# A change to a kernel

A Trainium2 kernel in Tile for eight cores. Each change is traced through the code before it is run; then its result is given, and at the end why.

## The inputs

From the reference program:

~~~python
D_MODEL = 1024
BATCH = 1
SEQ = 2048
DEPTH = 1
N_MIXERS = 2
MEM_LEN = 256
GDN_HEADS = 8
GDN_HEAD_DIM = D_MODEL // GDN_HEADS
GDN_WIDTH = GDN_HEADS * GDN_HEAD_DIM
CONV_WIDTH = 4
CHUNK = 64
DIFF_HEADS = 8
DIFF_HEAD_DIM = D_MODEL // (2 * DIFF_HEADS)
DIFF_WIDTH = 2 * DIFF_HEADS * DIFF_HEAD_DIM
Q_BLOCK = 128
MEM_HEADS = 4
MEM_HEAD_DIM = 128
MEM_WIDTH = MEM_HEADS * MEM_HEAD_DIM
D_FF = 4 * D_MODEL
ALPHA = (2.0 * DEPTH) ** 0.25
BETA_INIT = (8.0 * DEPTH) ** -0.25
LN_EPS = 1e-5
RMS_EPS = 1e-6
GDN_IN = 4 * GDN_WIDTH + 2 * GDN_HEADS + MEM_WIDTH
DIFF_IN = 3 * DIFF_WIDTH + MEM_WIDTH
GDN_CAT = GDN_WIDTH + MEM_WIDTH
DIFF_CAT = DIFF_WIDTH + MEM_WIDTH
kernel_name = 'hybrid_gdn_diffattn_memxattn_deepnorm'
_drawn_inputs = setup_float32
def setup_float32(seed: int = 0) -> dict:
    key = jax.random.key(0)
    ks = iter(jax.random.split(key, 40))
    nrm = lambda shape, s: jax.random.normal(next(ks), shape, jnp.float32) * s
    gain = lambda n: 1.0 + nrm((n,), 0.02)
    bias = lambda n: nrm((n,), 0.02)
    d = D_MODEL
    inp = {}
    inp['x'] = nrm((BATCH, SEQ, d), 1.0)
    inp['mem'] = nrm((BATCH, MEM_LEN, d), 1.0)
    inp['mem_ln_g'] = gain(d)
    inp['mem_ln_b'] = bias(d)
    inp['w_mem_kv'] = nrm((d, 2 * MEM_WIDTH), d ** -0.5)
    inp['l0_w_in'] = nrm((d, GDN_IN), d ** -0.5)
    inp['l0_conv_w'] = nrm((CONV_WIDTH, 3 * GDN_WIDTH), CONV_WIDTH ** -0.5)
    inp['l0_a_log'] = jnp.log(jax.random.uniform(next(ks), (GDN_HEADS,), jnp.float32, 1.0, 16.0))
    dt = jnp.exp(jax.random.uniform(next(ks), (GDN_HEADS,), jnp.float32, math.log(1e-3), math.log(1e-1)))
    inp['l0_dt_bias'] = dt + jnp.log(-jnp.expm1(-dt))
    inp['l0_gate_norm_w'] = gain(GDN_HEAD_DIM)
    inp['l0_w_out'] = nrm((GDN_CAT, d), GDN_CAT ** -0.5 * BETA_INIT)
    inp['l0_ln1_g'] = gain(d)
    inp['l0_ln1_b'] = bias(d)
    inp['l0_w_ff1'] = nrm((d, D_FF), d ** -0.5)
    inp['l0_w_ff2'] = nrm((D_FF, d), D_FF ** -0.5 * BETA_INIT)
    inp['l0_ln2_g'] = gain(d)
    inp['l0_ln2_b'] = bias(d)
    inp['l1_w_in'] = nrm((d, DIFF_IN), d ** -0.5)
    inp['l1_lambda_q1'] = nrm((DIFF_HEAD_DIM,), 0.1)
    inp['l1_lambda_k1'] = nrm((DIFF_HEAD_DIM,), 0.1)
    inp['l1_lambda_q2'] = nrm((DIFF_HEAD_DIM,), 0.1)
    inp['l1_lambda_k2'] = nrm((DIFF_HEAD_DIM,), 0.1)
    inp['l1_subln_w'] = gain(2 * DIFF_HEAD_DIM)
    inp['l1_w_out'] = nrm((DIFF_CAT, d), DIFF_CAT ** -0.5 * BETA_INIT)
    inp['l1_ln1_g'] = gain(d)
    inp['l1_ln1_b'] = bias(d)
    inp['l1_w_ff1'] = nrm((d, D_FF), d ** -0.5)
    inp['l1_w_ff2'] = nrm((D_FF, d), D_FF ** -0.5 * BETA_INIT)
    inp['l1_ln2_g'] = gain(d)
    inp['l1_ln2_b'] = bias(d)
    return inp
def setup_float32(seed=0):
    import zlib
    import numpy as np
    out = dict(_drawn_inputs(seed))
    spreads = {}
    factors = {'mem_ln_g': 8.0,
     'mem_ln_b': 29.39,
     'l0_gate_norm_w': 26.736,
     'l0_ln1_g': 2.709,
     'l0_ln1_b': 2.8,
     'l0_ln2_g': 8.084,
     'l0_ln2_b': 8.148}
    for name, (base, spread) in spreads.items():
        noise = np.random.default_rng([zlib.crc32(name.encode()), seed]).standard_normal(out[name].shape)
        drawn = base * np.exp(spread * noise) if base else spread * noise
        out[name] = __import__('jax').numpy.asarray(drawn.astype(out[name].dtype))
    for name, factor in factors.items():
        out[name] = (out[name] * factor).astype(out[name].dtype)
    return out
def setup_inputs():
    return {k: jnp.asarray(v).astype(jnp.bfloat16) for k, v in setup_float32(0).items()}
~~~

## The kernel

This version passes the check below.

~~~python
import numpy as np
import concourse.bass as bass
import concourse.tile as tile
from concourse import mybir
from concourse.kernels.custom_comms.mesh import (
    tile_mesh_allgather_device,
    tile_mesh_alltoall_device,
)
F32 = mybir.dt.float32
BF = mybir.dt.bfloat16
ALU = mybir.AluOpType
ACTF = mybir.ActivationFunctionType
AX = mybir.AxisListType
ALPHA = 2.0 ** 0.25
GROUPS = [list(range(8))]
def input_shard_spec():
    return {}
def _consts():
    p = np.arange(128)
    c64 = np.arange(64)
    loc = p % 64
    blk = p // 64
    c = {}
    c["ident"] = np.eye(128)
    c["gt"] = ((p[:, None] > p[None, :]) & (blk[:, None] == blk[None, :])) * 1.0
    c["le"] = ((p[:, None] <= p[None, :]) & (blk[:, None] == blk[None, :])) * 1.0
    c["blk0"] = np.repeat((blk == 0)[:, None], 128, 1) * 1.0
    c["blk1"] = np.repeat((blk == 1)[:, None], 128, 1) * 1.0
    c["le64"] = (loc[:, None] <= c64[None, :]) * 1.0
    c["lt64n"] = (loc[:, None] < c64[None, :]) * -1.0
    c["eye64"] = (loc[:, None] == c64[None, :]) * 1.0
    for s in (1, 2, 4, 8, 16, 32):
        same = (loc[:, None] // (2 * s)) == (c64[None, :] // (2 * s))
        m = same & ((loc[:, None] % (2 * s)) < s) & ((c64[None, :] % (2 * s)) >= s)
        c["lev%d" % s] = m * 1.0
    return c
F32_CONSTS = ["gt", "le", "blk0", "blk1"]
BF_CONSTS = ["le64", "lt64n", "ident", "eye64", "lev1", "lev2", "lev4", "lev8", "lev16", "lev32"]
def kernel(tc, ins, outs):
    nc = tc.nc
    V, S, P, T, SP = nc.vector, nc.scalar, nc.gpsimd, nc.tensor, nc.sync
    x = ins["x"][0]
    out = outs[0][0]
    w_in = ins["l0_w_in"].rearrange("(k p) n -> p k n", p=128)
    pid = SP.partition_id()
    from contextlib import ExitStack
    with ExitStack() as es:
        cp = es.enter_context(tc.tile_pool(name="cp", bufs=1))
        sp = es.enter_context(tc.tile_pool(name="sp", bufs=1))
        mp = es.enter_context(tc.tile_pool(name="mp", bufs=1))
        pp = es.enter_context(tc.tile_pool(name="pp", bufs=1, space=bass.MemoryType.PSUM))
        KB = 1024
        def mt_(off, shape, dt, name):
            return mp.tile(shape, dt, offset=int(off * KB), name=name)
        slots = {}
        def region(base, items):
            o = base
            for nm, kb, n in items:
                slots[nm] = [o, kb, n, 0]
                o += kb * n
            return o
        def rot(nm, shape, dt):
            s = slots[nm]
            off = s[0] + s[1] * (s[3] % s[2])
            s[3] += 1
            return mt_(off, shape, dt, nm)
        region(56, [("r0", 4, 1), ("hT", 8, 1), ("x10", 2, 1), ("x1T0", 2, 1), ("yo0", 2, 1)])
        slots["pr"] = [56, 1, 4, 0]
        region(56, [("mem", 4, 1), ("mlT", 4, 1), ("mkv", 4, 1), ("mv", 2, 1), ("mq", 2, 1), ("mine", 0.5, 1)])
        assert region(74, [("xt", 2, 4), ("xT", 8, 2), ("e", 2, 2), ("t1", 1, 4)]) <= 106
        assert region(106, [("wA", 8, 1), ("wmq", 8, 1), ("wkv", 2, 1), ("mg", 2, 1), ("mb", 2, 1), ("xoT", 4, 1), ("pre", 1.03125, 6)]) <= 138.25
        GB = 138.25
        gend = region(GB, [
            ("kdB", 2, 2), ("AB", 1, 2), ("MT", 2, 2), ("QT", 1, 2), ("vt", 1, 2),
            ("kT", 1, 2), ("qT", 1, 1), ("vT", 1, 1),
            ("gle", 1, 1), ("D", 0.5, 1), ("DnS", 0.5, 2), ("DI", 0.5, 2), ("egr", 1, 2),
            ("kd", 1, 1), ("nkg", 1, 1), ("qd", 1, 1),
            ("nL", 0.5, 1), ("AT", 0.5, 1), ("Cs", 0.5, 6), ("TT", 0.5, 2), ("TM", 0.5, 2), ("Y", 0.5, 2),
            ("t2", 1, 3), ("rl", 2, 1), ("zg", 1, 4),
        ])
        region(GB + 32, [("r1", 4, 1), ("x11", 2, 1), ("x1T1", 2, 1), ("yo1", 2, 1)])
        for h in range(2):
            slots["rel%d" % h] = [slots["yo%d" % h][0], 1, 2, 0]
        def psum(tag, bufs, cols=512, dt=F32):
            return pp.tile([128, cols], dt, tag=tag, bufs=bufs, name="ps_" + tag)
        def mmps(cols=512, dt=F32):
            return psum("mm", 2, cols, dt)
        def fps(cols=512, dt=F32):
            return psum("f", 2, cols, dt)
        def lps(cols=512, dt=F32):
            return psum("l", 2, cols, dt)
        cn = _consts()
        arr = np.concatenate([cn[k] for k in F32_CONSTS], 1).astype(np.float32)
        t32 = nc.inline_tensor(np.ascontiguousarray(arr), name="c32")
        c32 = cp.tile([128, arr.shape[1]], F32, name="c32")
        import ml_dtypes
        arrb = np.concatenate([cn[k] for k in BF_CONSTS], 1).astype(ml_dtypes.bfloat16)
        tb = nc.inline_tensor(np.ascontiguousarray(arrb), name="cbf")
        cbf = cp.tile([128, arrb.shape[1]], BF, name="cbf")
        C = {}
        o = 0
        for k in F32_CONSTS:
            C[k] = c32[:, o : o + cn[k].shape[1]]
            o += cn[k].shape[1]
        o = 0
        for k in BF_CONSTS:
            C[k] = cbf[:, o : o + cn[k].shape[1]]
            o += cn[k].shape[1]
        SP.dma_start(out=cbf[:], in_=tb[:, :])
        ident = C["ident"]
        xts = {}
        def load_x(q):
            for t in range(4):
                xx = rot("xt", [128, 1024], BF)
                i = q * 4 + t
                (SP if q or t % 2 == 0 else S).dma_start(out=xx[:], in_=x[i * 128 : (i + 1) * 128, :])
                xts[i] = xx
        load_x(0)
        wA = rot("wA", [128, 8, 512], BF)
        def load_wA(j):
            SP.dma_start(out=wA[:, :, j * 128 : (j + 1) * 128], in_=w_in[:, :, bass.ds(pid * 128 + j * 1024, 128)])
        load_wA(1)
        cw = cp.tile([128, 3, 4], BF, name="cw")
        for j in range(3):
            SP.dma_start(
                out=cw[:, j, :],
                in_=ins["l0_conv_w"][:, bass.ds(pid * 128 + j * 1024, 128)].rearrange("t c -> c t"),
            )
        wab = cp.tile([128, 8, 2], BF, name="wab")
        for j in range(2):
            SP.dma_start(out=wab[:, :, j : j + 1], in_=w_in[:, :, bass.ds(pid + 4096 + 8 * j, 1)])
        sc2 = cp.tile([128, 2], BF, name="sc2")
        SP.dma_start(out=sc2[:, 0:1], in_=ins["l0_a_log"][bass.ds(pid, 1)].partition_broadcast(128))
        SP.dma_start(out=sc2[:, 1:2], in_=ins["l0_dt_bias"][bass.ds(pid, 1)].partition_broadcast(128))
        SP.dma_start(out=c32[:], in_=t32[:, :])
        load_wA(0)
        load_wA(2)
        load_wA(3)
        gw = cp.tile([128, 1], BF, name="gw")
        SP.dma_start(out=gw[:], in_=ins["l0_gate_norm_w"].rearrange("(p o) -> p o", o=1))
        S.preload_act_table_set("natural_log_exp_and_others")
        ones_b = cp.tile([128, 128], BF, name="ones_b")
        V.memset(ones_b[:], 1.0)
        eps_ap = {}
        for i, v in enumerate((1e-6, 128e-6, 1e-5)):
            eps_ap[v] = cp.tile([128, 1], F32, tag="eps%d" % i, name="eps")
            V.memset(eps_ap[v][:], v)
        cwf = cp.tile([128, 12], F32, name="cwf")
        V.tensor_copy(cwf[:], cw[:].rearrange("p a b -> p (a b)"))
        dg = cp.tile([128, 12, 128], BF, name="dg")
        for j in (4, 5, 6, 7, 0, 1, 2, 3, 8, 9, 10, 11):
            (V if j // 4 == 1 else P).tensor_scalar(dg[:, j, :], ident, cwf[:, j : j + 1], None, ALU.mult)
        nea = cp.tile([128, 1], F32, name="nea")
        S.activation(nea[:], sc2[:, 0:1], ACTF.Exp)
        V.tensor_scalar(nea[:], nea[:], -1.0, None, ALU.mult)
        dtb = cp.tile([128, 1], F32, name="dtb")
        V.tensor_copy(dtb[:], sc2[:, 1:2])
        hgw = cp.tile([128, 1], F32, name="hgw")
        V.tensor_copy(hgw[:], gw[:])
        eye4 = C["eye64"].unsqueeze(1).broadcast_to([128, 4, 64])
        kdBs = [rot("kdB", [128, 4, 2, 128], BF) for _ in range(2)]
        ABs = [rot("AB", [128, 4, 2, 64], BF) for _ in range(2)]
        for i in range(2):
            P.memset(kdBs[i][:], 0.0)
            P.memset(ABs[i][:], 0.0)
        def fl(t):
            return t[:].rearrange("p a b -> p (a b)")
        def silu(dst, ps, scale=None):
            c = rot("t1", [128, 512], BF)
            V.tensor_scalar(c[:], ps[:], -40.0, None, ALU.max)
            e = rot("e", [128, 512], F32)
            S.activation(e[:], c[:], ACTF.Exp, scale=-1.0)
            S.activation(e[:], e[:], ACTF.Ln, bias=1.0)
            sg = rot("t1", [128, 512], BF)
            S.activation(sg[:], e[:], ACTF.Exp, scale=-1.0)
            if scale is None:
                V.tensor_tensor(dst, c[:], sg[:], ALU.mult)
            else:
                V.scalar_tensor_tensor(dst, c[:], scale, sg[:], ALU.mult, ALU.mult)
        def rsqrt2(dst, src, tmp, eps, scale=1.0):
            S.activation(tmp, src, ACTF.Ln, bias=eps_ap[eps][:], scale=scale)
            S.activation(dst, tmp, ACTF.Exp, scale=-0.5)
        pre = {}
        zgs = {}
        zparts = {}
        abs_ = {}
        def front(q):
            xT = rot("xT", [128, 8, 512], BF)
            for t in range(4):
                ps = mmps(1024, BF)
                pv = ps[:].rearrange("p (k c) -> p k c", k=8)
                for k in range(8):
                    T.transpose(pv[:, k, :], xts[q * 4 + t][:, k * 128 : (k + 1) * 128], ident)
                dst = xT[:, :, t * 128 : (t + 1) * 128]
                if t != 2:
                    V.tensor_copy(dst, pv)
                else:
                    S.copy(dst, pv)
            psab = fps(8)
            pab = psab[:].rearrange("p (t c) -> p t c", c=2)
            for t in range(4):
                for k in range(8):
                    T.matmul(pab[:, t, :], lhsT=xT[:, k, t * 128 : (t + 1) * 128], rhs=wab[:, k, :], start=(k == 0), stop=(k == 7))
            ab = sp.tile([128, 4, 2], F32, tag="ab", bufs=2, name="ab")
            V.tensor_copy(ab[:], pab)
            abs_[q] = ab
            def pj(j):
                ps = mmps()
                for k in range(8):
                    T.matmul(ps[:], lhsT=wA[:, k, j * 128 : (j + 1) * 128], rhs=xT[:, k, :], start=(k == 0), stop=(k == 7))
                return ps
            def zpart():
                ps = pj(3)
                zgs[q] = rot("zg", [128, 512], BF)
                silu(zgs[q][:], ps, hgw[:])
            zparts[q] = zpart
            for j in (1, 0, 2):
                ps = pj(j)
                if True:
                    pt = rot("pre", [128, 515], BF)
                    if q == 0:
                        P.memset(pt[:, 0:3], 0.0)
                    else:
                        P.tensor_copy(pt[:, 0:3], pre[q - 1, j][:, 512:515])
                    S.copy(pt[:, 3:], ps[:])
                    pre[q, j] = pt
        def gates(q):
            ab = abs_[q]
            def small(nm, bufs=1):
                return sp.tile([128, 4], F32, tag=nm, bufs=bufs, name=nm)
            y = small("gy")
            V.tensor_scalar(y[:], ab[:, :, 0], dtb[:], None, ALU.add)
            na = small("gna")
            V.tensor_scalar(na[:], y[:], -1.0, None, ALU.mult)
            V.tensor_tensor(na[:], na[:], y[:], ALU.min)
            e = small("ge")
            S.activation(e[:], na[:], ACTF.Exp)
            l = small("gl")
            S.activation(l[:], e[:], ACTF.Ln, bias=1.0)
            V.scalar_tensor_tensor(l[:], y[:], 0.0, l[:], ALU.max, ALU.add)
            g = small("gg", 2)
            V.tensor_scalar(g[:], l[:], nea[:], None, ALU.mult)
            tb_ = small("gtb")
            V.tensor_scalar(tb_[:], ab[:, :, 1], -40.0, None, ALU.max)
            S.activation(tb_[:], tb_[:], ACTF.Exp, scale=-1.0)
            beta = small("beta", 2)
            V.tensor_scalar(tb_[:], tb_[:], 1.0, None, ALU.add)
            V.reciprocal(beta[:], tb_[:])
            pc = fps(16)
            for i, nm in enumerate(["le", "gt", "blk0", "blk1"]):
                T.matmul(pc[:, i * 4 : (i + 1) * 4], lhsT=C[nm], rhs=g[:], start=True, stop=True)
            ec = sp.tile([128, 4, 4], F32, tag="ec", bufs=3, name="ec")
            S.activation(fl(ec), pc[:], ACTF.Exp)
            gl = rot("gle", [128, 4, 64], F32)
            P.tensor_tensor(gl[:], C["le64"].unsqueeze(1).broadcast_to([128, 4, 64]), g[:].unsqueeze(2).broadcast_to([128, 4, 64]), ALU.mult)
            pd = fps(256)
            T.matmul(pd[:], lhsT=C["gt"], rhs=fl(gl), start=True, stop=True)
            D = rot("D", [128, 4, 64], BF)
            S.activation(fl(D), pd[:], ACTF.Exp)
            Db = D
            P.tensor_tensor(Db[:], D[:], beta[:].unsqueeze(2).broadcast_to([128, 4, 64]), ALU.mult)
            DnS = rot("DnS", [128, 4, 64], BF)
            DI = rot("DI", [128, 4, 64], BF)
            P.tensor_tensor(DnS[:], Db[:], C["lt64n"].unsqueeze(1).broadcast_to([128, 4, 64]), ALU.mult)
            P.tensor_tensor(DI[:], Db[:], C["le64"].unsqueeze(1).broadcast_to([128, 4, 64]), ALU.mult)
            nkg = small("nkgc", 2)
            V.tensor_scalar(nkg[:], ec[:, 0, :], -1.0, None, ALU.mult)
            bkd = small("bkdc", 2)
            V.tensor_tensor(bkd[:], ec[:, 1, :], beta[:], ALU.mult)
            def mk_egr():
                egr = rot("egr", [128, 4, 2, 64], BF)
                pr = fps()
                for a in range(2):
                    T.matmul(pr[:, a * 256 : a * 256 + 256], lhsT=C["blk%d" % a], rhs=fl(gl), start=True, stop=True)
                S.activation(egr[:].rearrange("p t a b -> p a t b"), pr[:].rearrange("p (a t b) -> p a t b", a=2, b=64), ACTF.Exp)
                return egr
            return dict(ec=ec, mk_egr=mk_egr, DnS=DnS, DI=DI, nkg=nkg, bkd=bkd)
        GA = {}
        def gA(q):
            def conv_silu(j):
                a = rot("qT kT vT".split()[j], [128, 512], BF)
                ps = fps()
                for w in range(4):
                    T.matmul(ps[:], lhsT=dg[:, j * 4 + w, :], rhs=pre[q, j][:, w : w + 512], start=(w == 0), stop=(w == 3))
                silu(a[:], ps)
                if j < 2:
                    sq = rot("t1", [128, 512], BF)
                    (V if j else P).tensor_tensor(sq[:], a[:], a[:], ALU.mult)
                    p2 = fps()
                    T.matmul(p2[:], lhsT=ones_b[:], rhs=sq[:], start=True, stop=True)
                    rn = rot("t1", [128, 512], BF)
                    rl_ = rot("e", [128, 512], F32)
                    rsqrt2(rn[:], p2[:], rl_[:], 1e-6 if j else 128e-6, 1.0 if j else 128.0)
                    V.tensor_tensor(a[:], a[:], rn[:], ALU.mult)
                return a
            kT = conv_silu(1)
            G = gates(q)
            pK = fps(256)
            for t in range(4):
                for a in range(2):
                    cs = slice(t * 128 + a * 64, t * 128 + a * 64 + 64)
                    T.matmul(pK[a * 64 : a * 64 + 64, t * 64 : t * 64 + 64], lhsT=kT[:, cs], rhs=kT[:, cs], start=True, stop=True)
            nL = rot("nL", [128, 4, 64], BF)
            V.tensor_tensor(nL[:], pK[:].rearrange("p (a b) -> p a b", b=64), G["DnS"][:], ALU.mult)
            qT = conv_silu(0)
            pQ = fps(256)
            for t in range(4):
                for a in range(2):
                    cs = slice(t * 128 + a * 64, t * 128 + a * 64 + 64)
                    T.matmul(pQ[a * 64 : a * 64 + 64, t * 64 : t * 64 + 64], lhsT=kT[:, cs], rhs=qT[:, cs], start=True, stop=True)
            AT = rot("AT", [128, 4, 64], BF)
            V.tensor_tensor(AT[:], pQ[:].rearrange("p (a b) -> p a b", b=64), G["DI"][:], ALU.mult)
            pk = fps(512, BF)
            for t in range(4):
                T.transpose(pk[:, t * 128 : (t + 1) * 128], kT[:, t * 128 : (t + 1) * 128], ident)
            kd = rot("kd", [128, 4, 128], BF)
            nkg = rot("nkg", [128, 4, 128], BF)
            pk3 = pk[:].rearrange("p (a b) -> p a b", a=4)
            V.tensor_tensor(kd[:], pk3, G["bkd"][:].unsqueeze(2).broadcast_to([128, 4, 128]), ALU.mult)
            V.tensor_tensor(nkg[:], pk3, G["nkg"][:].unsqueeze(2).broadcast_to([128, 4, 128]), ALU.mult)
            vT = conv_silu(2)
            pv = fps(512, BF)
            for t in range(4):
                T.transpose(pv[:, t * 128 : (t + 1) * 128], vT[:, t * 128 : (t + 1) * 128], ident)
            vt = rot("vt", [128, 4, 128], BF)
            S.copy(fl(vt), pv[:])
            egr = G["mk_egr"]()
            qd = rot("qd", [128, 512], BF)
            P.tensor_tensor(qd[:], qT[:], egr[:].rearrange("p a b c -> p (a b c)"), ALU.mult)
            zparts[q]()
            GA[q] = dict(G=G, vt=vt, nL=nL, AT=AT, kd=kd, nkg=nkg, qd=qd)
        def gL(q):
            A = GA[q]
            nL, AT, kd, nkg, qd = A["nL"], A["AT"], A["kd"], A["nkg"], A["qd"]
            Cs = {}
            for s in (1, 2, 4, 8, 16, 32):
                Cs[s] = rot("Cs", [128, 4, 64], BF)
                (V if s < 4 else P).tensor_tensor(Cs[s][:], nL[:], C["lev%d" % s].unsqueeze(1).broadcast_to([128, 4, 64]), ALU.mult)
            def mm64(ps, L, R):
                for t in range(4):
                    for a in range(2):
                        r = slice(a * 64, a * 64 + 64)
                        T.matmul(ps[r, t * 64 : t * 64 + 64], lhsT=L[r, t, :], rhs=R(r, t), start=True, stop=True)
            TT = rot("TT", [128, 4, 64], BF)
            V.tensor_tensor(TT[:], Cs[1][:], eye4, ALU.add)
            pX = lps(256)
            mm64(pX, TT, lambda r, t: C["eye64"][r, :])
            TM = rot("TM", [128, 4, 64], BF)
            S.copy(fl(TM), pX[:])
            for s in (2, 4, 8, 16, 32):
                pX = lps(256)
                cT = TM
                mm64(pX, Cs[s], lambda r, t: cT[r, t, :])
                Y = rot("Y", [128, 4, 64], BF)
                V.tensor_tensor(Y[:], pX[:].rearrange("p (a b) -> p a b", b=64), eye4, ALU.add)
                pT = lps(256)
                mm64(pT, TT, lambda r, t: Y[r, t, :])
                TM2 = rot("TM", [128, 4, 64], BF)
                S.copy(fl(TM2), pT[:])
                if s < 32:
                    pT2 = lps(256)
                    cTT = TT
                    mm64(pT2, Y, lambda r, t: cTT[r, t, :])
                    TT = rot("TT", [128, 4, 64], BF)
                    V.tensor_copy(fl(TT), pT2[:])
                TM = TM2
            kdB, AB = kdBs[q % 2], ABs[q % 2]
            pf = lps()
            for t in range(4):
                for a in range(2):
                    r = slice(a * 64, a * 64 + 64)
                    T.matmul(pf[r, t * 128 : t * 128 + 128], lhsT=TM[r, t, :], rhs=kd[r, t, :], start=True, stop=True)
            pf3 = pf[:].rearrange("p (a b) -> p a b", a=4)
            S.copy(kdB[0:64, :, 0, :], pf3[0:64])
            V.tensor_copy(kdB[64:128, :, 1, :], pf3[64:128])
            pf = lps(256)
            mm64(pf, TM, lambda r, t: AT[r, t, :])
            pf3 = pf[:].rearrange("p (a b) -> p a b", a=4)
            S.copy(AB[0:64, :, 0, :], pf3[0:64])
            V.tensor_copy(AB[64:128, :, 1, :], pf3[64:128])
            MT = rot("MT", [128, 8, 128], BF)
            QT = rot("QT", [128, 8, 64], BF)
            for t in range(4):
                pm = lps(384)
                T.matmul(pm[:, 0:256], lhsT=nkg[:, t, :], rhs=kdB[:, t, :, :].rearrange("p a b -> p (a b)"), start=True, stop=True)
                T.matmul(pm[:, 256:384], lhsT=nkg[:, t, :], rhs=AB[:, t, :, :].rearrange("p a b -> p (a b)"), start=True, stop=True)
                S.copy(MT[:, 2 * t : 2 * t + 2, :].rearrange("p a b -> p (a b)"), pm[:, 0:256])
                V.tensor_tensor(QT[:, 2 * t : 2 * t + 2, :].rearrange("p a b -> p (a b)"), pm[:, 256:384], qd[:, t * 128 : t * 128 + 128], ALU.add)
            A.update(MT=MT, QT=QT, kdB=kdB, AB=AB)
        st = {"S": None}
        SB = psum("S", 1)
        oT = {}
        og = {}
        def gB(q):
            A = GA[q]
            G, vt, MT, QT, kdB, AB = A["G"], A["vt"], A["MT"], A["QT"], A["kdB"], A["AB"]
            if q % 2 == 0:
                og[q // 2] = sp.tile([128, 8, 128], BF, tag="ogt", name="ogt")
            ogt = og[q // 2]
            po = psum("o", 1)
            for i in range(8):
                t, a = i // 2, i % 2
                oc = po[:, i * 64 : i * 64 + 64]
                Sp = st["S"]
                first = Sp is None
                sl = (q * 8 + i) % 4
                pS = SB[:, sl * 128 : sl * 128 + 128]
                T.matmul(pS, lhsT=kdB[:, t, a, :], rhs=vt[:, t, :], start=True, stop=first)
                if not first:
                    T.matmul(pS, lhsT=MT[:, i, :], rhs=Sp[:], start=False, stop=True)
                Sn = sp.tile([128, 128], BF, tag="Sst", bufs=3, name="Sst")
                if first:
                    V.tensor_copy(Sn[:], pS)
                else:
                    V.scalar_tensor_tensor(Sn[:], Sp[:], G["ec"][:, 2 + a, t : t + 1], pS, ALU.mult, ALU.add)
                T.matmul(oc, lhsT=vt[:, t, :], rhs=AB[:, t, a, :], start=True, stop=first)
                if not first:
                    T.matmul(oc, lhsT=Sp[:], rhs=QT[:, i, :], start=False, stop=True)
                st["S"] = Sn
            sq = rot("t2", [128, 512], BF)
            S.activation(sq[:], po[:], ACTF.Square)
            oz = rot("t2", [128, 512], BF)
            V.tensor_tensor(oz[:], po[:], zgs[q][:], ALU.mult)
            p2 = fps()
            T.matmul(p2[:], lhsT=ones_b[:], rhs=sq[:], start=True, stop=True)
            rn = rot("t2", [128, 512], BF)
            rl_ = rot("rl", [128, 512], F32)
            rsqrt2(rn[:], p2[:], rl_[:], 1e-6, 1.0 / 128)
            n = q % 2
            V.tensor_tensor(ogt[:, n * 4 : n * 4 + 4, :].rearrange("p a b -> p (a b)"), oz[:], rn[:], ALU.mult)
            if n == 1:
                oa = sp.tile([128, 8, 128], BF, tag="oa", name="oa")
                tile_mesh_alltoall_device(tc, oa[:], ogt[:], replica_groups=GROUPS)
                oT[q // 2] = oa
        def layer_norm(r, g, b, dst):
            stt = sp.tile([128, 2, 6], F32, tag="bst", bufs=2, name="bst")
            for i in range(2):
                V.bn_stats(stt[:, i, :], r[:, i * 512 : (i + 1) * 512])
            ag = sp.tile([128, 2], F32, tag="bag", bufs=2, name="bag")
            V.bn_aggr(ag[:], stt[:].rearrange("p a b -> p (a b)"))
            rs = sp.tile([128, 1], F32, tag="brs", bufs=2, name="brs")
            rsqrt2(rs[:], ag[:, 1:2], rs[:], 1e-5)
            nm = sp.tile([128, 1], F32, tag="bnm", bufs=2, name="bnm")
            V.tensor_scalar(nm[:], ag[:, 0:1], rs[:], -1.0, ALU.mult, ALU.mult)
            for i in range(2):
                c = slice(i * 512, (i + 1) * 512)
                S.activation(dst[:, c], r[:, c], ACTF.Identity, bias=nm[:], scale=rs[:])
                V.tensor_tensor(dst[:, c], dst[:, c], g[:, c], ALU.mult)
                V.tensor_tensor(dst[:, c], dst[:, c], b[:, c], ALU.add)
        mT = {}
        M = {}
        bc = {}
        def bload(t, n):
            SP.dma_start(out=t[:], in_=ins[n][:].partition_broadcast(128))
            return t
        def load_mem():
            M["mem"] = rot("mem", [128, 2, 1024], BF)
            SP.dma_start(out=M["mem"][:], in_=ins["mem"][0].rearrange("(t p) d -> p t d", p=128))
            M["g"] = bload(rot("mg", [128, 1024], BF), "mem_ln_g")
            M["b"] = bload(rot("mb", [128, 1024], BF), "mem_ln_b")
            M["wkv"] = rot("wkv", [128, 8, 128], BF)
            SP.dma_start(out=M["wkv"][:], in_=ins["w_mem_kv"].rearrange("(k p) n -> p k n", p=128)[:, :, bass.ds(pid * 128, 128)])
            M["xo"] = []
            for h in range(2):
                t = sp.tile([128, 1024], BF, tag="xo%d" % h, name="xo")
                SP.dma_start(out=t[:], in_=x[bass.ds(pid * 128 + h * 1024, 128), :])
                M["xo"].append(t)
            M["wmq"] = rot("wmq", [128, 8, 512], BF)
            SP.dma_start(out=M["wmq"][:], in_=w_in[:, :, 4112:4624])
            for n in ["l0_ln1_g", "l0_ln1_b", "l0_ln2_g", "l0_ln2_b"]:
                bc[n] = bload(cp.tile([128, 1024], BF, tag="bc_" + n, name="bc_" + n), n)
        def memory1():
            mem = M["mem"]
            for i in range(2):
                layer_norm(mem[:, i, :], M["g"], M["b"], mem[:, i, :])
            mlT = rot("mlT", [128, 8, 256], BF)
            for i in range(2):
                ps = mmps(1024, BF)
                pv = ps[:].rearrange("p (k c) -> p k c", k=8)
                for k in range(8):
                    T.transpose(pv[:, k, :], mem[:, i, k * 128 : (k + 1) * 128], ident)
                S.copy(mlT[:, :, i * 128 : (i + 1) * 128], pv)
            ps = mmps(256)
            for k in range(8):
                T.matmul(ps[:], lhsT=M["wkv"][:, k, :], rhs=mlT[:, k, :], start=(k == 0), stop=(k == 7))
            mine = rot("mine", [128, 256], BF)
            S.copy(mine[:], ps[:])
            mkv = rot("mkv", [128, 8, 256], BF)
            tile_mesh_allgather_device(tc, mkv[:], mine[:], "R p f -> S p R f", replica_groups=GROUPS)
            M["mkv"] = mkv
        def memory2():
            mkv = M["mkv"]
            mv = rot("mv", [128, 2, 4, 128], BF)
            ps = mmps(1024, BF)
            pv = ps[:].rearrange("p (m d c) -> p m d c", m=2, d=4)
            for m in range(2):
                for d in range(4):
                    T.transpose(pv[:, m, d, :], mkv[:, 4 + d, m * 128 : (m + 1) * 128], ident)
            S.copy(mv[:].rearrange("p m d c -> p (m d c)"), ps[:])
            xoT = rot("xoT", [128, 8, 256], BF)
            for h in range(2):
                ps = mmps(1024, BF)
                pv = ps[:].rearrange("p (k c) -> p k c", k=8)
                for k in range(8):
                    T.transpose(pv[:, k, :], M["xo"][h][:, k * 128 : (k + 1) * 128], ident)
                S.copy(xoT[:, :, h * 128 : (h + 1) * 128], pv)
            mq = rot("mq", [128, 4, 256], BF)
            for d in range(0, 4, 2):
                ps = mmps(512)
                for i in range(2):
                    for k in range(8):
                        T.matmul(ps[:, i * 256 : i * 256 + 256], lhsT=M["wmq"][:, k, (d + i) * 128 : (d + i + 1) * 128], rhs=xoT[:, k, :], start=(k == 0), stop=(k == 7))
                S.copy(mq[:, d : d + 2, :].rearrange("p a b -> p (a b)"), ps[:])
            M["mv"], M["mq"] = mv, mq
        def memory3():
            mkv, mv, mq = M["mkv"], M["mv"], M["mq"]
            sc = 128.0 ** -0.5
            for h in range(2):
                mt = sp.tile([128, 4, 128], BF, tag="mT%d" % h, name="mT")
                mT[h] = mt
                for dd in range(2):
                    ps = mmps()
                    p3 = ps[:].rearrange("p (a b) -> p a b", a=2)
                    for i in range(2):
                        T.matmul(p3[:, i, :], lhsT=mq[:, dd * 2 + i, h * 128 : (h + 1) * 128], rhs=mkv[:, dd * 2 + i, :], start=True, stop=True)
                    mx = sp.tile([128, 2], F32, tag="mx", bufs=2, name="mx")
                    V.tensor_reduce(mx[:], p3, axis=AX.X, op=ALU.max)
                    V.tensor_scalar(mx[:], mx[:], -sc, None, ALU.mult)
                    pr = rot("pr", [128, 2, 256], BF)
                    sm = sp.tile([128, 2], F32, tag="sm", bufs=2, name="sm")
                    for i in range(2):
                        S.activation(pr[:, i, :], p3[:, i, :], ACTF.Exp, bias=mx[:, i : i + 1], scale=sc, accum_out=sm[:, i : i + 1])
                    V.reciprocal(sm[:], sm[:])
                    for i in range(2):
                        V.tensor_scalar(pr[:, i, :], pr[:, i, :], sm[:, i : i + 1], None, ALU.mult)
                    pt = mmps(512, BF)
                    for i in range(2):
                        for m in range(2):
                            T.transpose(pt[:, (i * 2 + m) * 128 : (i * 2 + m + 1) * 128], pr[:, i, m * 128 : (m + 1) * 128], ident)
                    prT = rot("pr", [128, 4, 128], BF)
                    S.copy(fl(prT), pt[:])
                    pmt = mmps(256)
                    for i in range(2):
                        d = dd * 2 + i
                        for m in range(2):
                            T.matmul(pmt[:, i * 128 : (i + 1) * 128], lhsT=mv[:, m, d, :], rhs=prT[:, i * 2 + m, :], start=(m == 0), stop=(m == 1))
                    V.tensor_copy(mt[:, dd * 2 : dd * 2 + 2, :].rearrange("p a b -> p (a b)"), pmt[:])
        W = {"f1": [], "f2": []}
        f1v = ins["l0_w_ff1"].rearrange("(k p) n -> p k n", p=128)
        f2v = ins["l0_w_ff2"].rearrange("(k p) n -> p k n", p=128)
        def load_wout():
            W["wout"] = mt_(0, [128, 12, 1024], BF, "wout")
            SP.dma_start(out=W["wout"][:], in_=ins["l0_w_out"].rearrange("(k p) n -> p k n", p=128))
        def load_f1(i):
            t = mt_([24, 74][i], [128, 4, 4096], BF, "f1")
            for q in range(2):
                SP.dma_start(out=t[:, 2 * q : 2 * q + 2, :], in_=f1v[:, 4 * i + 2 * q : 4 * i + 2 * q + 2, :])
            W["f1"].append(t)
        def load_f2(i):
            t = mt_([106, GB][i], [128, 16, 1024], BF, "f2")
            for q in range(0, 16, 4):
                SP.dma_start(out=t[:, q : q + 4, :], in_=f2v[:, 16 * i + q : 16 * i + q + 4, :])
            for q in range(16):
                W["f2"].append(t[:, q, :])
        def stageB(h):
            oa, mt, xo = oT[h], mT[h], M["xo"][h]
            r = rot("r%d" % h, [128, 1024], F32)
            for n in range(2):
                c = slice(n * 512, (n + 1) * 512)
                ps = mmps()
                for k in range(12):
                    kk = (k + 8) % 12
                    l = mt[:, kk - 8, :] if kk >= 8 else oa[:, kk, :]
                    T.matmul(ps[:], lhsT=l, rhs=W["wout"][:, kk, c], start=(k == 0), stop=(k == 11))
                V.scalar_tensor_tensor(r[:, c], xo[:, c], ALPHA, ps[:], ALU.mult, ALU.add)
            x1 = rot("x1%d" % h, [128, 1024], BF)
            layer_norm(r, bc["l0_ln1_g"], bc["l0_ln1_b"], x1)
            x1T = rot("x1T%d" % h, [128, 8, 128], BF)
            ps = mmps(1024, BF)
            for k in range(8):
                T.transpose(ps[:, k * 128 : (k + 1) * 128], x1[:, k * 128 : (k + 1) * 128], ident)
            S.copy(fl(x1T), ps[:])
            hT = rot("hT", [128, 32, 128], BF)
            for f in range(8):
                ps = mmps()
                for j in range(4):
                    for k in range(8):
                        T.matmul(ps[:, j * 128 : (j + 1) * 128], lhsT=W["f1"][k // 4][:, k % 4, (f * 4 + j) * 128 : (f * 4 + j + 1) * 128], rhs=x1T[:, k, :], start=(k == 0), stop=(k == 7))
                rl = rot("rel%d" % h, [128, 512], BF)
                S.activation(rl[:], ps[:], ACTF.Relu)
                V.tensor_tensor(hT[:, f * 4 : f * 4 + 4, :].rearrange("p a b -> p (a b)"), rl[:], rl[:], ALU.mult)
            r2 = rot("r%d" % h, [128, 1024], F32)
            pss = [mmps(), mmps()]
            for half in range(2):
                for n in range(2):
                    c = slice(n * 512, (n + 1) * 512)
                    for k in range(16 * half, 16 * half + 16):
                        T.matmul(pss[n][:], lhsT=hT[:, k, :], rhs=W["f2"][k][:, c], start=(k == 0), stop=(k == 31))
            for n in range(2):
                c = slice(n * 512, (n + 1) * 512)
                V.scalar_tensor_tensor(r2[:, c], x1[:, c], ALPHA, pss[n][:], ALU.mult, ALU.add)
            yo = rot("yo%d" % h, [128, 1024], BF)
            layer_norm(r2, bc["l0_ln2_g"], bc["l0_ln2_b"], yo)
            ev = nc.dram_tensor("ev%d" % h, [1024, 1024], BF)
            tile_mesh_allgather_device(tc, ev[:, :], yo[:], "R p f -> S (R p) f", replica_groups=GROUPS)
            SP.dma_start(out=out[h * 1024 : (h + 1) * 1024, :], in_=ev[:, :])
        front(0)
        load_x(1)
        gA(0)
        load_mem()
        front(1)
        gL(0)
        load_x(2)
        gA(1)
        gB(0)
        load_wout()
        load_f1(0)
        memory1()
        front(2)
        gL(1)
        load_x(3)
        gA(2)
        gB(1)
        memory2()
        front(3)
        gL(2)
        gA(3)
        load_f1(1)
        load_f2(0)
        gB(2)
        memory3()
        gL(3)
        gB(3)
        load_f2(1)
        stageB(0)
        stageB(1)
~~~

## The check

Each version is built for the chip and then run in the instruction-level simulator with its race detector on. The run must end, and the outputs must be finite and agree with the reference within bounds. A version can fail by a data race, a semaphore race, a deadlock, NaN or inf, wrong values, a read of memory that it has not written, or a refusal by the build. The simulator fills memory that was never written with NaN and refuses most reads of bytes that still belong to an earlier tile. Tile gives a tile its slot at its first write; tiles of one tag take their slots in the order in which the code first writes them, while other ready work may be reordered; a deadlock over slots is found when the kernel is built.

## Change 1, to the kernel above

~~~diff
--- before.py
+++ after.py
@@ -76,7 +76,7 @@
             ("gle", 1, 1), ("D", 0.5, 1), ("DnS", 0.5, 2), ("DI", 0.5, 2), ("egr", 1, 2),
             ("kd", 1, 1), ("nkg", 1, 1), ("qd", 1, 1),
             ("nL", 0.5, 1), ("AT", 0.5, 1), ("Cs", 0.5, 6), ("TT", 0.5, 2), ("TM", 0.5, 2), ("Y", 0.5, 2),
-            ("t2", 1, 3), ("rl", 2, 1), ("zg", 1, 4),
+            ("t2", 1, 3), ("sqq", 1, 2), ("zg", 1, 4),
         ])
         region(GB + 32, [("r1", 4, 1), ("x11", 2, 1), ("x1T1", 2, 1), ("yo1", 2, 1)])
         for h in range(2):
@@ -138,13 +138,9 @@
         load_wA(3)
         gw = cp.tile([128, 1], BF, name="gw")
         SP.dma_start(out=gw[:], in_=ins["l0_gate_norm_w"].rearrange("(p o) -> p o", o=1))
-        S.preload_act_table_set("natural_log_exp_and_others")
+        S.preload_act_table_set("exp_and_others")
         ones_b = cp.tile([128, 128], BF, name="ones_b")
         V.memset(ones_b[:], 1.0)
-        eps_ap = {}
-        for i, v in enumerate((1e-6, 128e-6, 1e-5)):
-            eps_ap[v] = cp.tile([128, 1], F32, tag="eps%d" % i, name="eps")
-            V.memset(eps_ap[v][:], v)
         cwf = cp.tile([128, 12], F32, name="cwf")
         V.tensor_copy(cwf[:], cw[:].rearrange("p a b -> p (a b)"))
         dg = cp.tile([128, 12, 128], BF, name="dg")
@@ -156,7 +152,7 @@
         dtb = cp.tile([128, 1], F32, name="dtb")
         V.tensor_copy(dtb[:], sc2[:, 1:2])
         hgw = cp.tile([128, 1], F32, name="hgw")
-        V.tensor_copy(hgw[:], gw[:])
+        V.tensor_scalar(hgw[:], gw[:], 0.5, None, ALU.mult)
         eye4 = C["eye64"].unsqueeze(1).broadcast_to([128, 4, 64])
         kdBs = [rot("kdB", [128, 4, 2, 128], BF) for _ in range(2)]
         ABs = [rot("AB", [128, 4, 2, 64], BF) for _ in range(2)]
@@ -165,21 +161,10 @@
             P.memset(ABs[i][:], 0.0)
         def fl(t):
             return t[:].rearrange("p a b -> p (a b)")
-        def silu(dst, ps, scale=None):
-            c = rot("t1", [128, 512], BF)
-            V.tensor_scalar(c[:], ps[:], -40.0, None, ALU.max)
+        def silu2(dst, ps):
             e = rot("e", [128, 512], F32)
-            S.activation(e[:], c[:], ACTF.Exp, scale=-1.0)
-            S.activation(e[:], e[:], ACTF.Ln, bias=1.0)
-            sg = rot("t1", [128, 512], BF)
-            S.activation(sg[:], e[:], ACTF.Exp, scale=-1.0)
-            if scale is None:
-                V.tensor_tensor(dst, c[:], sg[:], ALU.mult)
-            else:
-                V.scalar_tensor_tensor(dst, c[:], scale, sg[:], ALU.mult, ALU.mult)
-        def rsqrt2(dst, src, tmp, eps, scale=1.0):
-            S.activation(tmp, src, ACTF.Ln, bias=eps_ap[eps][:], scale=scale)
-            S.activation(dst, tmp, ACTF.Exp, scale=-0.5)
+            S.activation(e[:], ps[:], ACTF.Tanh, scale=0.5)
+            V.scalar_tensor_tensor(dst, e[:], 1.0, ps[:], ALU.add, ALU.mult)
         pre = {}
         zgs = {}
         zparts = {}
@@ -192,7 +177,7 @@
                 for k in range(8):
                     T.transpose(pv[:, k, :], xts[q * 4 + t][:, k * 128 : (k + 1) * 128], ident)
                 dst = xT[:, :, t * 128 : (t + 1) * 128]
-                if t != 2:
+                if t == 2:
                     V.tensor_copy(dst, pv)
                 else:
                     S.copy(dst, pv)
@@ -212,7 +197,7 @@
             def zpart():
                 ps = pj(3)
                 zgs[q] = rot("zg", [128, 512], BF)
-                silu(zgs[q][:], ps, hgw[:])
+                silu2(zgs[q][:], ps)
             zparts[q] = zpart
             for j in (1, 0, 2):
                 ps = pj(j)
@@ -233,19 +218,24 @@
             na = small("gna")
             V.tensor_scalar(na[:], y[:], -1.0, None, ALU.mult)
             V.tensor_tensor(na[:], na[:], y[:], ALU.min)
-            e = small("ge")
-            S.activation(e[:], na[:], ACTF.Exp)
+            u = small("ge")
+            S.activation(u[:], na[:], ACTF.Exp)
+            p1 = small("gp1")
+            V.tensor_scalar(p1[:], u[:], 1.0, None, ALU.add)
             l = small("gl")
-            S.activation(l[:], e[:], ACTF.Ln, bias=1.0)
+            V.tensor_tensor(l[:], u[:], u[:], ALU.mult)
+            V.scalar_tensor_tensor(l[:], l[:], -0.3068528, u[:], ALU.mult, ALU.add)
+            for _ in range(2):
+                E = small("gE")
+                S.activation(E[:], l[:], ACTF.Exp, scale=-1.0)
+                V.tensor_tensor(E[:], E[:], p1[:], ALU.mult)
+                V.scalar_tensor_tensor(l[:], l[:], -1.0, E[:], ALU.add, ALU.add)
             V.scalar_tensor_tensor(l[:], y[:], 0.0, l[:], ALU.max, ALU.add)
             g = small("gg", 2)
             V.tensor_scalar(g[:], l[:], nea[:], None, ALU.mult)
-            tb_ = small("gtb")
-            V.tensor_scalar(tb_[:], ab[:, :, 1], -40.0, None, ALU.max)
-            S.activation(tb_[:], tb_[:], ACTF.Exp, scale=-1.0)
             beta = small("beta", 2)
-            V.tensor_scalar(tb_[:], tb_[:], 1.0, None, ALU.add)
-            V.reciprocal(beta[:], tb_[:])
+            S.activation(beta[:], ab[:, :, 1], ACTF.Tanh, scale=0.5)
+            V.tensor_scalar(beta[:], beta[:], 0.125, 0.125, ALU.mult, ALU.add)
             pc = fps(16)
             for i, nm in enumerate(["le", "gt", "blk0", "blk1"]):
                 T.matmul(pc[:, i * 4 : (i + 1) * 4], lhsT=C[nm], rhs=g[:], start=True, stop=True)
@@ -257,16 +247,12 @@
             T.matmul(pd[:], lhsT=C["gt"], rhs=fl(gl), start=True, stop=True)
             D = rot("D", [128, 4, 64], BF)
             S.activation(fl(D), pd[:], ACTF.Exp)
-            Db = D
-            P.tensor_tensor(Db[:], D[:], beta[:].unsqueeze(2).broadcast_to([128, 4, 64]), ALU.mult)
-            DnS = rot("DnS", [128, 4, 64], BF)
+            DnM = rot("DnS", [128, 4, 64], BF)
             DI = rot("DI", [128, 4, 64], BF)
-            P.tensor_tensor(DnS[:], Db[:], C["lt64n"].unsqueeze(1).broadcast_to([128, 4, 64]), ALU.mult)
-            P.tensor_tensor(DI[:], Db[:], C["le64"].unsqueeze(1).broadcast_to([128, 4, 64]), ALU.mult)
+            P.tensor_tensor(DnM[:], D[:], C["lt64n"].unsqueeze(1).broadcast_to([128, 4, 64]), ALU.mult)
+            P.tensor_tensor(DI[:], D[:], C["le64"].unsqueeze(1).broadcast_to([128, 4, 64]), ALU.mult)
             nkg = small("nkgc", 2)
             V.tensor_scalar(nkg[:], ec[:, 0, :], -1.0, None, ALU.mult)
-            bkd = small("bkdc", 2)
-            V.tensor_tensor(bkd[:], ec[:, 1, :], beta[:], ALU.mult)
             def mk_egr():
                 egr = rot("egr", [128, 4, 2, 64], BF)
                 pr = fps()
@@ -274,7 +260,7 @@
                     T.matmul(pr[:, a * 256 : a * 256 + 256], lhsT=C["blk%d" % a], rhs=fl(gl), start=True, stop=True)
                 S.activation(egr[:].rearrange("p t a b -> p a t b"), pr[:].rearrange("p (a t b) -> p a t b", a=2, b=64), ACTF.Exp)
                 return egr
-            return dict(ec=ec, mk_egr=mk_egr, DnS=DnS, DI=DI, nkg=nkg, bkd=bkd)
+            return dict(ec=ec, mk_egr=mk_egr, DnM=DnM, DI=DI, nkg=nkg, beta=beta)
         GA = {}
         def gA(q):
             def conv_silu(j):
@@ -282,16 +268,7 @@
                 ps = fps()
                 for w in range(4):
                     T.matmul(ps[:], lhsT=dg[:, j * 4 + w, :], rhs=pre[q, j][:, w : w + 512], start=(w == 0), stop=(w == 3))
-                silu(a[:], ps)
-                if j < 2:
-                    sq = rot("t1", [128, 512], BF)
-                    (V if j else P).tensor_tensor(sq[:], a[:], a[:], ALU.mult)
-                    p2 = fps()
-                    T.matmul(p2[:], lhsT=ones_b[:], rhs=sq[:], start=True, stop=True)
-                    rn = rot("t1", [128, 512], BF)
-                    rl_ = rot("e", [128, 512], F32)
-                    rsqrt2(rn[:], p2[:], rl_[:], 1e-6 if j else 128e-6, 1.0 if j else 128.0)
-                    V.tensor_tensor(a[:], a[:], rn[:], ALU.mult)
+                silu2(a[:], ps)
                 return a
             kT = conv_silu(1)
             G = gates(q)
@@ -300,9 +277,27 @@
                 for a in range(2):
                     cs = slice(t * 128 + a * 64, t * 128 + a * 64 + 64)
                     T.matmul(pK[a * 64 : a * 64 + 64, t * 64 : t * 64 + 64], lhsT=kT[:, cs], rhs=kT[:, cs], start=True, stop=True)
+            sq = rot("t1", [128, 512], BF)
+            V.tensor_tensor(sq[:], kT[:], kT[:], ALU.mult)
+            p4 = fps(4)
+            for t in range(4):
+                T.matmul(p4[:, t : t + 1], lhsT=sq[:, t * 128 : (t + 1) * 128], rhs=ones_b[:, 0:1], start=True, stop=True)
+            vsc = sp.tile([128, 4], F32, tag="vsc", bufs=2, name="vsc")
+            V.tensor_scalar(vsc[:], p4[:], 0.25, 1e-6, ALU.mult, ALU.add)
+            bet = sp.tile([128, 4], F32, tag="bet", bufs=2, name="bet")
+            V.reciprocal(bet[:], vsc[:])
+            V.tensor_tensor(bet[:], bet[:], G["beta"][:], ALU.mult)
+            P.tensor_scalar(vsc[:], vsc[:], 0.5, None, ALU.pow)
+            bkd = sp.tile([128, 4], F32, tag="bkdc", bufs=2, name="bkdc")
+            V.tensor_tensor(bkd[:], G["ec"][:, 1, :], bet[:], ALU.mult)
+            betb = bet[:].unsqueeze(2).broadcast_to([128, 4, 64])
+            V.tensor_tensor(G["DnM"][:], G["DnM"][:], betb, ALU.mult)
+            P.tensor_tensor(G["DI"][:], G["DI"][:], betb, ALU.mult)
             nL = rot("nL", [128, 4, 64], BF)
-            V.tensor_tensor(nL[:], pK[:].rearrange("p (a b) -> p a b", b=64), G["DnS"][:], ALU.mult)
+            V.tensor_tensor(nL[:], pK[:].rearrange("p (a b) -> p a b", b=64), G["DnM"][:], ALU.mult)
             qT = conv_silu(0)
+            sqq = rot("sqq", [128, 512], BF)
+            S.activation(sqq[:], qT[:], ACTF.Square, scale=0.128)
             pQ = fps(256)
             for t in range(4):
                 for a in range(2):
@@ -316,19 +311,19 @@
             kd = rot("kd", [128, 4, 128], BF)
             nkg = rot("nkg", [128, 4, 128], BF)
             pk3 = pk[:].rearrange("p (a b) -> p a b", a=4)
-            V.tensor_tensor(kd[:], pk3, G["bkd"][:].unsqueeze(2).broadcast_to([128, 4, 128]), ALU.mult)
+            V.tensor_tensor(kd[:], pk3, bkd[:].unsqueeze(2).broadcast_to([128, 4, 128]), ALU.mult)
             V.tensor_tensor(nkg[:], pk3, G["nkg"][:].unsqueeze(2).broadcast_to([128, 4, 128]), ALU.mult)
             vT = conv_silu(2)
             pv = fps(512, BF)
             for t in range(4):
                 T.transpose(pv[:, t * 128 : (t + 1) * 128], vT[:, t * 128 : (t + 1) * 128], ident)
             vt = rot("vt", [128, 4, 128], BF)
-            S.copy(fl(vt), pv[:])
+            V.tensor_tensor(vt[:], pv[:].rearrange("p (a b) -> p a b", a=4), vsc[:].unsqueeze(2).broadcast_to([128, 4, 128]), ALU.mult)
             egr = G["mk_egr"]()
             qd = rot("qd", [128, 512], BF)
             P.tensor_tensor(qd[:], qT[:], egr[:].rearrange("p a b c -> p (a b c)"), ALU.mult)
             zparts[q]()
-            GA[q] = dict(G=G, vt=vt, nL=nL, AT=AT, kd=kd, nkg=nkg, qd=qd)
+            GA[q] = dict(G=G, vt=vt, sqq=sqq, nL=nL, AT=AT, kd=kd, nkg=nkg, qd=qd)
         def gL(q):
             A = GA[q]
             nL, AT, kd, nkg, qd = A["nL"], A["AT"], A["kd"], A["nkg"], A["qd"]
@@ -421,13 +416,20 @@
             S.activation(sq[:], po[:], ACTF.Square)
             oz = rot("t2", [128, 512], BF)
             V.tensor_tensor(oz[:], po[:], zgs[q][:], ALU.mult)
+            p4 = fps(4)
+            for t in range(4):
+                cs = slice(t * 128, t * 128 + 128)
+                T.matmul(p4[:, t : t + 1], lhsT=A["sqq"][:, cs], rhs=ones_b[:, 0:1], start=True, stop=False)
+                T.matmul(p4[:, t : t + 1], lhsT=sq[:, cs], rhs=ones_b[:, 0:1], start=False, stop=True)
+            ro = sp.tile([128, 4], F32, tag="ro", bufs=2, name="ro")
+            V.tensor_scalar(ro[:], p4[:], 1.0 / 128, 5.12e-10, ALU.mult, ALU.add)
+            P.tensor_scalar(ro[:], ro[:], -0.5, None, ALU.pow)
+            dgo = rot("t2", [128, 4, 128], BF)
+            V.tensor_tensor(dgo[:], ident.unsqueeze(1).broadcast_to([128, 4, 128]), ro[:].unsqueeze(2).broadcast_to([128, 4, 128]), ALU.mult)
             p2 = fps()
-            T.matmul(p2[:], lhsT=ones_b[:], rhs=sq[:], start=True, stop=True)
-            rn = rot("t2", [128, 512], BF)
-            rl_ = rot("rl", [128, 512], F32)
-            rsqrt2(rn[:], p2[:], rl_[:], 1e-6, 1.0 / 128)
+            T.matmul(p2[:], lhsT=ones_b[:], rhs=fl(dgo), start=True, stop=True)
             n = q % 2
-            V.tensor_tensor(ogt[:, n * 4 : n * 4 + 4, :].rearrange("p a b -> p (a b)"), oz[:], rn[:], ALU.mult)
+            V.scalar_tensor_tensor(ogt[:, n * 4 : n * 4 + 4, :].rearrange("p a b -> p (a b)"), oz[:], hgw[:], p2[:], ALU.mult, ALU.mult)
             if n == 1:
                 oa = sp.tile([128, 8, 128], BF, tag="oa", name="oa")
                 tile_mesh_alltoall_device(tc, oa[:], ogt[:], replica_groups=GROUPS)
@@ -439,7 +441,7 @@
             ag = sp.tile([128, 2], F32, tag="bag", bufs=2, name="bag")
             V.bn_aggr(ag[:], stt[:].rearrange("p a b -> p (a b)"))
             rs = sp.tile([128, 1], F32, tag="brs", bufs=2, name="brs")
-            rsqrt2(rs[:], ag[:, 1:2], rs[:], 1e-5)
+            P.tensor_scalar(rs[:], ag[:, 1:2], 1e-5, -0.5, ALU.add, ALU.pow)
             nm = sp.tile([128, 1], F32, tag="bnm", bufs=2, name="bnm")
             V.tensor_scalar(nm[:], ag[:, 0:1], rs[:], -1.0, ALU.mult, ALU.mult)
             for i in range(2):
@@ -615,14 +617,14 @@
         gB(0)
         load_wout()
         load_f1(0)
+        front(2)
         memory1()
-        front(2)
         gL(1)
         load_x(3)
         gA(2)
         gB(1)
+        front(3)
         memory2()
-        front(3)
         gL(2)
         gA(3)
         load_f1(1)
~~~

### Trace

1. Hunks in order.
 - Region list: `("rl", 2, 1)` becomes `("sqq", 1, 2)`.
 - Preload set becomes `exp_and_others`; the `eps_ap` tiles go.
 - `hgw` is now half of `gw`.
 - `silu` and `rsqrt2` give way to `silu2` (Tanh, tag `e`).
 - `front`: the copy engines swap; `zpart` calls `silu2`.
 - `gates`: softplus by two Newton trips (tags `gp1`, `gE`); `beta` by Tanh; `DnM` and `DI` without beta; `bkd` leaves.
 - `gA`: q and k are not normalised; `p4`, `vsc`, `bet`, `bkdc` and `sqq` are added; `vt` is scaled by `vsc`.
 - `gB`: `p4`, `ro`, `dgo`, and `p2` as a broadcast.
 - `layer_norm`: `rs` by pow on GpSimd.
 - Schedule: `front(2)` precedes `memory1`, `front(3)` precedes `memory2`.

2. Does the region still hold? `rl` took 2 KiB; `sqq` takes 2 x 1 KiB, [128,512] bf16 being 1024 bytes. The end stays GB + 42.5 = 180.75 KiB, and `zg` does not move.

3. Do small tiles overflow SBUF? In bytes per partition, with 32-byte padding, mp is 185088.
 - cp: 2048 + 1408 + 4x32 + 256 + 64 + 3072 + 3x32 + 8192 = 15264.
 - sp: ab 64, six single gate tags 192, gg/beta/nkgc 192, ec 192, vsc/bet/bkdc 192, Sst 768, ogt and oa 4096, ro 64, bst/bag/brs/bnm 320, xo 4096, mT 2048, mx/sm 128: 12352.
 It fits by about 100 bytes. The change adds 7x32 (gp1, gE, bet, vsc and ro, less gtb) and drops 3x32 for eps: net 128. Any hidden SBUF use by the collective helpers is not printed.

4. Does any reader of a removed name remain? `eps_ap` was read only in `rsqrt2`, whose callers in `gA`, `gB` and `layer_norm` are all replaced. `G["DnS"]` and `G["bkd"]` become `G["DnM"]` and a local `bkd`; `G["beta"]` is returned. No stale name is left.

5. Is the scale of `silu2` accounted for? `(tanh(x/2)+1)*x` is 2 silu(x), so k' = 2k, q' = 2q, v' = 2v, z' = 2z. `hgw` = 0.5 gw cancels z'. The second operand `ps` is PSUM and `e` is SBUF: one PSUM tensor input, as the Trainium skill's PSUM page requires. Tanh is bounded, so losing the -40 clamp admits no overflow.

6. Softplus: `l` starts at u - 0.3068528u². For u = 1 it is 0.6931. For u = 0.5 it is 0.4233 against 0.4055; one trip `l - 1 + (1+u)exp(-l)` leaves about 1.6e-4, the second about 1e-8. `gE` has one slot: trip two writes E after V has read the first E into `l`, so no cycle forms.

7. Does the delta rule survive without normalised k? Let n² = sum k² + 1e-6. `vsc` = 0.25 sum k'² + 1e-6 = n². `beta` = 0.125 tanh + 0.125 = sigmoid/4, so `bet` = sigmoid/(4n²). Pow then makes `vsc` = n, and `vt` = 2nv. With w' = 2n w, the recurrence needs coefficient (k_i·k_j)sigmoid_j/n_j², which is (k'_i·k'_j)·bet_j. `kd` = k'·bet·decay times w' gives the true state, and `nkg` = -k'e^g gives -2k·S, the matching term. `bet` sits on the source token, the partition of `pK`, as the old `beta` did; `p4` puts tokens on partitions by using `sq` as lhsT.

8. Output: `AT` and `qd` both give o' = 2 q·S, with q unnormalised. The old o equals o'/(2 sqrt(128(|q|²+1e-6))). Folding into the RMS needs mean(o'²) + 128e-6|q'|² + 5.12e-10. The code's `Square, scale=0.128` gives 0.016384 q'², and divided by 128 that is 128e-6 q'². The constant matches 512e-12. All factors agree.

9. Does `p2` carry the right column factor? `dgo[k,t,c]` = ident[k,c]·ro[k,t]; ones transposed times it gives ro[c,t] on every partition at column t*128+c. `po` columns are i*64 with i = 2t+a, the same token order. `hgw` is per channel on partitions, as `oz` is. The last instruction reads one PSUM tensor.

10. `p4` flags: in `gB` each column has start True, then start False. The skill's PSUM page says the first clears bits for the bank but not data. For t = 0..3 each group ends before the next opens, so no open sum is lost. Both operands are bf16.

11. PSUM slots of `f`, two: `pK` takes one and `p4` the other. `nL` reads `pK` after `bet`, which needs only `p4`. The q convolution's `ps` takes the slot of `p4` after `vsc`, and `pQ` follows. In `gB`, `p4` is free after `ro`, and `p2` needs only `dgo`. `pK` waits on the later `p4`, which has the other slot, so no cycle forms.

12. Lifetimes: `sqq` is written in gA(0), gA(1), gA(2), gA(3) to slots 0,1,0,1. gB(0) is traced before gA(2) and gB(1) before gA(3), so no live value is replaced. `t2` takes sq, oz, dgo: exactly three. `t1` and `e` have fewer users than before.

13. GpSimd operands: the pows read `vsc`, `ro` and `ag`, all SBUF; `p4` is evacuated by V first. GpSimd touches no PSUM. Pow in place on `vsc` follows V's reciprocal read; Tile tracks that WAR. Each core works on its own partitions. Whether pow is accepted on this engine the Trainium skill does not say. Values are positive thanks to the eps terms, so -0.5 gives no NaN.

14. Activation set: Exp and Tanh share `exp_and_others` per the skill's ScalarE page, and no Ln remains. A missing function would get a load from the compiler.

15. Reordering: front(2) needs x of load_x(2), traced earlier. Its `xT` slot 0 was last read by `zparts[0]` in gA(0), and its `pre` slots by gA(0) and front(1). front(3) similarly needs load_x(3), zparts[1] and gA(1). memory1 still precedes memory2 and memory3, and load_f2(0), which overlays `wmq`, `mg` and `xoT`, still follows memory2. `pr` over `mem` remains later than memory1. Nothing inverts.

16. Weighing: the algebra closes on every constant, and slots and orders close. The riskiest new access is `P.tensor_scalar(..., ALU.pow)` on `vsc`, between V's reads of n² and of n; Tile's tracked accesses and the later `vt` line close it. The remaining exposure is the space margin of about 100 bytes and the acceptance of pow on GpSimd, both build matters. The forecast is a pass.

Verdict before the run: it passes the check (chance of passing: 77 in 100).

### Result

The version was refused by the build.

~~~text
AssertionError: tensor_scalar on nc.gpsimd: op0=pow and op1=bypass must each be one of bypass, add, subtract, mult, max, min, is_equal, is_gt, is_ge, is_le, is_lt, the Pool engine's TENSOR_SCALAR op set (neuron-cc: NCC_IXCG966 "Instruction engine check failed (Pool)"; a bit-vector op pair is a Vector-engine-only form there, NCC_IBIR766). not_equal and the bit-vector ops run on nc.vector.tensor_scalar; divide, pow, mod and abs_max on neither engine's tensor_scalar
~~~

## Why change 1 failed

Another version passed the same check. Against the failing version:

~~~diff
--- before.py
+++ after.py
@@ -141,6 +141,10 @@
         S.preload_act_table_set("exp_and_others")
         ones_b = cp.tile([128, 128], BF, name="ones_b")
         V.memset(ones_b[:], 1.0)
+        hp = cp.tile([128, 4], F32, name="hp")
+        V.memset(hp[:], 0.5)
+        hm = cp.tile([128, 4], F32, name="hm")
+        V.memset(hm[:], -0.5)
         cwf = cp.tile([128, 12], F32, name="cwf")
         V.tensor_copy(cwf[:], cw[:].rearrange("p a b -> p (a b)"))
         dg = cp.tile([128, 12, 128], BF, name="dg")
@@ -287,7 +291,7 @@
             bet = sp.tile([128, 4], F32, tag="bet", bufs=2, name="bet")
             V.reciprocal(bet[:], vsc[:])
             V.tensor_tensor(bet[:], bet[:], G["beta"][:], ALU.mult)
-            P.tensor_scalar(vsc[:], vsc[:], 0.5, None, ALU.pow)
+            P.tensor_tensor(vsc[:], vsc[:], hp[:], ALU.pow)
             bkd = sp.tile([128, 4], F32, tag="bkdc", bufs=2, name="bkdc")
             V.tensor_tensor(bkd[:], G["ec"][:, 1, :], bet[:], ALU.mult)
             betb = bet[:].unsqueeze(2).broadcast_to([128, 4, 64])
@@ -423,7 +427,7 @@
                 T.matmul(p4[:, t : t + 1], lhsT=sq[:, cs], rhs=ones_b[:, 0:1], start=False, stop=True)
             ro = sp.tile([128, 4], F32, tag="ro", bufs=2, name="ro")
             V.tensor_scalar(ro[:], p4[:], 1.0 / 128, 5.12e-10, ALU.mult, ALU.add)
-            P.tensor_scalar(ro[:], ro[:], -0.5, None, ALU.pow)
+            P.tensor_tensor(ro[:], ro[:], hm[:], ALU.pow)
             dgo = rot("t2", [128, 4, 128], BF)
             V.tensor_tensor(dgo[:], ident.unsqueeze(1).broadcast_to([128, 4, 128]), ro[:].unsqueeze(2).broadcast_to([128, 4, 128]), ALU.mult)
             p2 = fps()
@@ -441,7 +445,8 @@
             ag = sp.tile([128, 2], F32, tag="bag", bufs=2, name="bag")
             V.bn_aggr(ag[:], stt[:].rearrange("p a b -> p (a b)"))
             rs = sp.tile([128, 1], F32, tag="brs", bufs=2, name="brs")
-            P.tensor_scalar(rs[:], ag[:, 1:2], 1e-5, -0.5, ALU.add, ALU.pow)
+            V.tensor_scalar(rs[:], ag[:, 1:2], 1e-5, None, ALU.add)
+            P.tensor_tensor(rs[:], rs[:], hm[:, 0:1], ALU.pow)
             nm = sp.tile([128, 1], F32, tag="bnm", bufs=2, name="bnm")
             V.tensor_scalar(nm[:], ag[:, 0:1], rs[:], -1.0, ALU.mult, ALU.mult)
             for i in range(2):
~~~

The message states the rule that decides the case: on `nc.gpsimd`, both ops of `tensor_scalar` must come from a list of bypass, add, subtract, mult, max, min and five comparisons. It adds that pow runs on neither engine's `tensor_scalar`.

The change issues three such instructions: `P.tensor_scalar(vsc[:], vsc[:], 0.5, None, ALU.pow)` in `gA`, `P.tensor_scalar(ro[:], ro[:], -0.5, None, ALU.pow)` in `gB`, and `P.tensor_scalar(rs[:], ag[:, 1:2], 1e-5, -0.5, ALU.add, ALU.pow)` in `layer_norm`. The message names `op0=pow and op1=bypass`. That pair fits the first two lines and not the third, which has add and pow. The `gA` line is likely the one met, since `gA(0)` is traced before `gB(0)` and `memory1()`. The third line breaks the same rule through its second op.

The repair replaces each with `P.tensor_tensor(..., ALU.pow)`, whose exponent comes from the new tiles `hp` and `hm`, filled by `V.memset` with 0.5 and -0.5. In `layer_norm` the add of 1e-5 moves to `V.tensor_scalar`. The values computed are meant to be the same, and the refused instruction form is gone, so this is a cure. The passing run shows that the build accepts pow in `tensor_tensor` on this engine.

On a chip. The build refuses this version, so no program exists and nothing reaches a chip.

The trace in hindsight. Step 13 went wrong. It reached the instructions and wrote "Whether pow is accepted on this engine the Trainium skill does not say", then moved on to the sign of the values. Step 16 counted that as remaining exposure and still forecast a pass. The op was never set beside the passing kernel, whose `P.tensor_scalar` uses only `ALU.mult`, and which has no pow on any engine: it takes its roots by `ACTF.Ln` and `ACTF.Exp`. Three first uses of an op on an engine were an open legality question.

Step 16's claim that tracked accesses and the `vt` line close the pow on `vsc` settles order only, not legality. Step 8's algebra agrees with a recount: 0.128 squared over 128 is 128e-6. Step 3's margin rests on assumed padding; the repair adds two more small tiles in `cp`, 64 bytes by that padding, and still builds.

To carry over. When a change moves a root or power from the activation engine to a GpSimd `tensor_scalar`, check each ALU op of that instruction against the engine's accepted set, which here excludes pow; an op that the passing kernel never uses there stays an open build risk.
